# A change to a kernel

A Trainium2 kernel in raw Bass. Each change is traced through the code before it is run; then its result is given, and at the end why.

## The inputs

From the reference program:

~~~python
D_MODEL = 1024
BATCH = 1
SEQ = 1024
DEPTH = 1
N_HEADS = 8
HEAD_DIM = 64
ATTN_WIDTH = N_HEADS * HEAD_DIM
CONV_CH = D_MODEL - ATTN_WIDTH
IN_COLS = 2 * CONV_CH + 3 * ATTN_WIDTH
CONV_WIDTH = 31
ROT_DIM = HEAD_DIM // 4
ROPE_THETA = 500000.0
DILATED_PATTERNS = ((128, 1), (512, 4), (2048, 16))
N_EXPERTS = 32
TOP_K = 4
D_FF = D_MODEL
SWIGLU_LIMIT = 7.0
SWIGLU_ALPHA = 1.702
MOE_BLOCK = 128
NORM_EPS = 1e-6
kernel_name = "hybrid_conv_dilated_attn_moe_adaln"
F32 = jnp.float32
_drawn_inputs = setup_inputs
def setup_inputs(seed: int = 0) -> dict:
    key = jax.random.key(seed)
    ks = jax.random.split(key, 24)
    def nrm(k, shape, scale):
        return jax.random.normal(k, shape, F32) * scale
    x = nrm(ks[0], (BATCH, SEQ, D_MODEL), 1.0)
    c = nrm(ks[1], (BATCH, D_MODEL), 1.0)
    positions = (jax.random.randint(ks[2], (BATCH, 1), 0, 4096, dtype=jnp.int32)
                 + jnp.arange(SEQ, dtype=jnp.int32)[None, :])
    return {
        "x": x,
        "c": c,
        "positions": positions,
        "w_ada": nrm(ks[3], (DEPTH, D_MODEL, 6 * D_MODEL), 0.5 * D_MODEL ** -0.5),
        "b_ada": nrm(ks[4], (DEPTH, 6 * D_MODEL), 0.02),
        "g_mix": 1.0 + nrm(ks[5], (DEPTH, D_MODEL), 0.05),
        "w_in": nrm(ks[6], (DEPTH, D_MODEL, IN_COLS), D_MODEL ** -0.5),
        "conv_w": nrm(ks[7], (DEPTH, CONV_WIDTH, 1, CONV_CH), CONV_WIDTH ** -0.5),
        "conv_b": nrm(ks[8], (DEPTH, CONV_CH), 0.02),
        "conv_ln_g": 1.0 + nrm(ks[9], (DEPTH, CONV_CH), 0.05),
        "conv_ln_b": nrm(ks[10], (DEPTH, CONV_CH), 0.02),
        "w_out": nrm(ks[11], (DEPTH, D_MODEL, D_MODEL), D_MODEL ** -0.5),
        "g_ffn": 1.0 + nrm(ks[12], (DEPTH, D_MODEL), 0.05),
        "w_router": nrm(ks[13], (DEPTH, D_MODEL, N_EXPERTS), D_MODEL ** -0.5),
        "b_router": nrm(ks[14], (DEPTH, N_EXPERTS), 0.01),
        "w_gu": nrm(ks[15], (DEPTH, N_EXPERTS, D_MODEL, 2 * D_FF), D_MODEL ** -0.5),
        "b_gu": nrm(ks[16], (DEPTH, N_EXPERTS, 2 * D_FF), 0.02),
        "w_down": nrm(ks[17], (DEPTH, N_EXPERTS, D_FF, D_MODEL), D_FF ** -0.5),
        "b_down": nrm(ks[18], (DEPTH, N_EXPERTS, D_MODEL), 0.02),
        "g_final": 1.0 + nrm(ks[19], (D_MODEL,), 0.05),
    }
def setup_inputs(seed=0):
    import zlib
    import numpy as np
    out = dict(_drawn_inputs(seed))
    spreads = {}
    factors = {'g_mix': 3.934,
     'conv_b': 6.215,
     'conv_ln_g': 4.508,
     'conv_ln_b': 21.65,
     'b_router': 13.891,
     'b_gu': 8.0,
     'b_down': 24.442,
     'g_ffn': 2.859}
    for name, (base, spread) in spreads.items():
        noise = np.random.default_rng([zlib.crc32(name.encode()), seed]).standard_normal(out[name].shape)
        drawn = base * np.exp(spread * noise) if base else spread * noise
        out[name] = __import__('jax').numpy.asarray(drawn.astype(out[name].dtype))
    for name, factor in factors.items():
        out[name] = (out[name] * factor).astype(out[name].dtype)
    return out
~~~

## The kernel

This version passes the check below. Parts that the changes do not touch are left out, as marked.

~~~python
import math
from contextlib import ExitStack
import numpy as np
import concourse.bass as bass
from concourse import mybir
F32 = mybir.dt.float32
BF16 = mybir.dt.bfloat16
I32 = mybir.dt.int32
U32 = mybir.dt.uint32
ALU = mybir.AluOpType
ACT = mybir.ActivationFunctionType
AX_X = mybir.AxisListType.X
P = 128
T = 1024
TT = T // P
D = 1024
KD = D // P
HALF = 512
CH = 512
CT = CH // P
TAPS = 31
PADDED = T + TAPS - 1
HEADS = 8
HD = 64
ROT = 16
THETA = 500000.0
QT = HEADS * HD // P
NE = 32
TOPK = 4
LIMIT = 7.0
ALPHA = 1.702
EPS = 1e-6
PIECE = 256
SLOTS = 256
WIDTHS = tuple(range(64, SLOTS + 1, 32))
CLASSES = len(WIDTHS)
MORE = 16
VISITS = NE + MORE
NEVER = 8192.0
RING = 12
RING1 = 8
BIG = 1e30
FT = D // P
LINKS_PER_VISIT = 7
ROUND = 12582912.0
TWO_PI_A = 6.28125
TWO_PI_B = float(np.float32(round((2 * math.pi - 6.28125) * 2**20) / 2**20))
TWO_PI_C = float(2 * math.pi - TWO_PI_A - TWO_PI_B)
class Chain:
    def __init__(self, engine, sem):
        self.engine, self.sem, self.count, self.base = engine, sem, 0, 0
    def loop(self, turn, per):
        self.start, self.per = self.count, per
        self.base = turn * per
    def end(self, times):
        assert self.count - self.start == self.per, (self.count - self.start, self.per)
        self.base = (times - 1) * self.per
    def mark(self, ins):
        self.count += 1
        ins.then_inc(self.sem, 1)
    def wait(self):
        self.engine.wait_ge(self.sem, self.base + self.count)
    def __call__(self, ins):
        self.mark(ins)
        self.wait()
def decoder_layer(nc, x, c, positions, w_ada, b_ada, g_mix, w_in, conv_w, conv_b, conv_ln_g, conv_ln_b,
                  w_out, g_ffn, w_router, b_router, w_gu, b_gu, w_down, b_down, g_final, out):
    ctx = ExitStack()
    with ctx:
        def sb(name, shape, dt=F32):
            return ctx.enter_context(nc.sbuf_tensor(name, shape, dt))
        def sem(name):
            return ctx.enter_context(nc.semaphore(name))
        xn_rows = nc.dram_tensor("xn_rows", (T, D), F32).ap()
        sum_rows = nc.dram_tensor("sum_rows", (T + SLOTS, D), F32).ap()
        ring = sb("ring", [P, RING, KD, PIECE])
        high = ring[:, RING1:RING].rearrange("p s k n -> p (s k n)")
        qT = high[:, 0:QT * T].rearrange("p (f t) -> p f t", f=QT)
        kT = high[:, QT * T:2 * QT * T].rearrange("p (f t) -> p f t", f=QT)
        at_h = 0
        at_u = at_h + KD * T
        at_y = at_u + CT * PADDED
        at_v = at_y + CT * T
        at_trig = at_v + TT * HALF
        at_mask = at_trig + 2 * T
        arena = sb("arena", [P, at_mask + T])
        def part(start, size, **dims):
            view = arena[:, start:start + size]
            if dims:
                (name, n), = dims.items()
                view = view.rearrange(f"p ({name} n) -> p {name} n", **{name: n})
            return view
# ... lines 93 to 113 left out
        h2T = [part(at_v + i * D, D, k=KD) for i in range(2)]
        acc_sb = [part(at_v + 2 * D + i * D, D) for i in range(2)]
        square = part(at_trig, D)
        b_down_sb = arena[0:NE, at_trig + D:at_trig + 2 * D]
        gate2_b = part(at_u + 2 * D, D)
        g_cols = part(at_u + 3 * D, TT * NE * 4).bitcast(BF16).rearrange("p (t e n) -> p t e n", t=TT, e=NE)
        gates = part(at_mask, TT * NE, t=TT)
        place = part(at_mask + TT * NE, TT * NE, t=TT)
        g_rest = part(at_mask + 2 * TT * NE, TT * NE, t=TT)
        is_before = part(at_y, MORE * NE, o=MORE)
        more_before = part(at_y + MORE * NE, MORE * NE, o=MORE)
        xT = part(at_v, KD * SLOTS, k=KD)
        got = [part(at_v + 2 * D + b * D, D) for b in range(2)]
        actT = part(at_y, FT * SLOTS, k=FT)
        yT = part(at_y + FT * SLOTS, KD * SLOTS, k=KD)
        y_nat = [part(at_h + b * D, D) for b in range(2)]
        onehot = part(at_h + 2 * D, TT * SLOTS // 2).bitcast(BF16).rearrange("p (t n) -> p t n", t=TT)
        g_buf, u_buf, s_buf, t_buf = (part(at_h + 3 * D + i * 2 * SLOTS, 2 * SLOTS, k=2) for i in range(4))
        fin = part(at_u, 4 * D, t=4)
        fin_square = part(at_y, D)
        g_fin_b = part(at_v, D)
# ... lines 135 to 140 left out
        C_ADA, C_MIX, C_FFN, C_CB, C_LG, C_LB = 8, 56, 64, 72, 76, 80
        conv_cols = sb("conv_cols", [P, TAPS * CT])
        bgu = sb("bgu", [P, NE, 2 * FT])
# ... lines 144 to 182 left out
        bias_e = sb("bias_e", [P, 2 * FT])
# ... lines 184 to 186 left out
        look = sb("look", [P, 2, 2])
        here = sb("here", [P, 2, 2])
# ... lines 189 to 195 left out
        v_int = sb("v_int", [P, 2, VISITS + 1], I32)
        o_tmp = sb("o_tmp", [P, 4, MORE])
        n_vis = sb("n_vis", [P, 1], I32)
        bank = [ctx.enter_context(nc.psum_tensor(f"bank{i}", [P, HALF], F32)) for i in range(4)]
        wide = [ctx.enter_context(nc.psum_tensor(f"wide{i}", [P, 2 * HALF], F32)) for i in range(2)]
        def half(i):
            return bank[i][:, :] if i < 4 else wide[(i - 4) // 2][:, (i % 2) * HALF:(i % 2 + 1) * HALF]
        list_ps = half(7)[:, 0:16].rearrange("p (b n) -> p b n", b=2)
        names = """small_loaded consts_made idents_made iotas_made chain_pool chain_dve
# ... lines 205 to 209 left out
            gate2_loaded b_down_loaded mixed mix_read x1_made ssq2_made rstd2_made xn_made xn_turned h2_low h2_high
            logits_summed top_made exp4_made picked_made gatesT_made bd_summed bd_read acc_made
            placed counted settles tables_ready zeros_made
            list_made list_summed gather_ready gathered_a gathered_b x2_turned x2_made
            pair_summed g_made pair_read t_made s_made act_made y_summed y_copied y_turned y_made
            scattered_a scattered_b g_final_loaded fin_ssq fin_rstd fin_made""".split()
        S = {n: sem(n) for n in names}
        dense_loaded = [sem(f"dense_loaded{i}") for i in range(RING1)]
        x_loaded = [sem(f"x_loaded{t}") for t in range(TT)]
        x_back = [sem(f"x_back{b}") for b in range(2)]
        xn_stored = [sem(f"xn_stored{b}") for b in range(2)]
        acc_stored = [sem(f"acc_stored{b}") for b in range(2)]
        fin_loaded = [sem(f"fin_loaded{b}") for b in range(4)]
        fin_stored = [sem(f"fin_stored{b}") for b in range(4)]
        piece_loaded = [sem(f"piece_loaded{i}") for i in range(RING)]
        def columns(w, first):
            return w[:, first:first + PIECE].rearrange("(k p) n -> p k n", p=P)
        def rows(v, n=P):
            return v.rearrange("(q p) -> q p", p=n)
        dense = [(columns(w_ada, i * PIECE), "mod_summed", i + 1) for i in range(8)]
        AG = len(dense)
        dense += [(columns(w_in, first), "ag_summed", used)
                  for first, used in ((0, 7), (CH, 8), (PIECE, 15), (CH + PIECE, 16))]
        QK = len(dense)
# ... lines 234 to 237 left out
        dense += [(columns(w_ada, (20 + i) * PIECE), "gates_summed", 5 + i) for i in range(4)]
        OUT = len(dense)
        dense += [(columns(w_out, i * PIECE), "mixed", TT) for i in range(4)]
        def dense_piece(n):
            return ring[:, n % RING1]
        def ring_slot(i):
            return (i + 6) % RING
        block = ctx.enter_context(nc.Block())
        @block.sync
        def _(sp):
            for t in range(TT):
                sp.dma_start(x_in[:, t, :], x[t * P:(t + 1) * P, :]).then_inc(x_loaded[t], 16)
            for n, (src, _, _) in enumerate(dense):
                if n >= RING1:
                    sp.wait_ge(S[dense[n - RING1][1]], dense[n - RING1][2])
                sp.dma_start(dense_piece(n), src).then_inc(dense_loaded[n % RING1], 16)
            def expert_piece(e, i):
                w, first = (w_gu, (i // 2) * PIECE + (i % 2) * D) if i < 8 else (w_down, (i - 8) * PIECE)
                return w[bass.ds(e, 1), :, first:first + PIECE].rearrange("a (k p) n -> p (a k) n", p=P)
            for i in range(RING):
                slot = ring_slot(i)
                if slot < RING1:
                    last = max(n for n in range(len(dense)) if n % RING1 == slot)
                    sp.wait_ge(S[dense[last][1]], dense[last][2])
                else:
                    sp.wait_ge(S["scored"], TT * HEADS)
                sp.dma_start(ring[:, slot], expert_piece(0, i)).then_inc(piece_loaded[i], 16)
            sp.wait_ge(S["tables_ready"], 1)
            with sp.Fori(1, VISITS) as v:
                cls = sp.value_load(v_int[0:1, 1, bass.ds(v, 1)], min_val=0, max_val=CLASSES)
                with sp.If(cls > 0):
                    e = sp.value_load(v_int[0:1, 0, bass.ds(v, 1)], min_val=0, max_val=NE - 1)
                    for i in range(RING):
                        if i < 8:
                            sp.wait_ge(S["pair_summed"], v * FT + (2 * (i // 2 + 1) - FT))
                        else:
                            sp.wait_ge(S["y_summed"], v * KD + (2 * (i - 7) - KD))
                        sp.dma_start(ring[:, ring_slot(i)], expert_piece(e, i)).then_inc(piece_loaded[i], 16)
            for t in range(TT):
                sp.wait_ge(S["fin_made"], t + 1)
                sp.dma_start(out[t * P:(t + 1) * P, :], fin[:, t % 4, :]).then_inc(fin_stored[t % 4], 16)
            for b in range(4):
                sp.wait_ge(fin_stored[b], 16 * TT // 4)
        @block.gpsimd
        def _(pool):
            link = Chain(pool, S["chain_pool"])
            G = nc.gpsimd
            def diagonal(m, view, value, base, pattern):
                link(G.affine_select(out=view, in_=view, compare_op=ALU.not_equal, fill=value, base=base, pattern=pattern,
                                     channel_multiplier=1))
# ... lines 288 to 313 left out
            def rsqrt_mean(t, sums, mean, result, ready, done):
                pool.wait_ge(S[ready], t + 1)
                link(G.tensor_scalar(mean[:, t:t + 1], sums[:, t:t + 1], 1.0 / D, EPS, ALU.mult, ALU.add))
                G.tensor_tensor(result[:, t:t + 1], mean[:, t:t + 1], minus_half[:, :], ALU.pow).then_inc(S[done], 1)
            for t in range(TT):
                rsqrt_mean(t, ssq, mean_sq, rstd, "ssq_made", "rstd_made")
            def reload(t):
                pool.dma_start(x_again[:, t % 2, :], x[t * P:(t + 1) * P, :]).then_inc(x_back[t % 2], 16)
# ... lines 322 to 354 left out
            def settle(before=None):
                if before is not None:
                    pool.wait_ge(S["settles"], before)
                G.tensor_tensor(settled[:, :], minus_half[0:1, :], minus_half[0:1, :], ALU.add).then_inc(S["settles"], 1)
            def gather(n, before=None):
                pool.wait_ge(S["gather_ready"], n + 1)
                settle(before)
                for b, done in enumerate(("gathered_a", "gathered_b")):
                    pool.indirect_dma_start(got[b], None, xn_rows, bass.IndirectOffsetOnAxis(ap=gather_i[:, b:b + 1], axis=0),
                                            bounds_check=T - 1, oob_is_err=False).then_inc(S[done], 16)
            def scatter(n):
                for b, done in enumerate(("scattered_a", "scattered_b")):
                    pool.wait_ge(S["y_made"], n * 4 + (2 * b + 2))
                    settle(n * 3 + (b + 1))
                    pool.indirect_dma_start(sum_rows, bass.IndirectOffsetOnAxis(ap=scatter_i[:, b:b + 1], axis=0), y_nat[b], None,
                                            bounds_check=T + SLOTS - 1, oob_is_err=True, compute_op=ALU.add).then_inc(S[done], 16)
            gather(0)
            with pool.Fori(0, VISITS) as v:
                cls = pool.value_load(v_int[0:1, 1, bass.ds(v, 1)], min_val=0, max_val=CLASSES)
                with pool.If(cls > 0):
                    scatter(v)
                    gather(v + 1, v * 3 + 3)
            n = pool.value_load(n_vis[0:1, 0:1], min_val=NE, max_val=VISITS)
            scatter(n)
            pool.wait_ge(S["scattered_a"], n * 16 + 32)
            settle(n * 3 + 3)
            pool.wait_ge(S["scattered_b"], n * 16 + 32)
# ... lines 382 to 391 left out
        def _(act):
            A = nc.scalar
# ... lines 394 to 453 left out
            def copy_attn(qt):
                act.wait_ge(S["attn_turned"], qt + 1)
                A.copy(attnT[:, :, qt * P:(qt + 1) * P], half(3).rearrange("p (f t) -> p f t", f=QT)).then_inc(S["attn_made"], 1)
            ITEMS = TT * HEADS
# ... lines 458 to 484 left out
            def turn_x(n):
                for k in range(KD):
                    if k % 2 == 0:
                        act.wait_ge(S["x2_turned"], n * 4 + (k // 2 + 1))
                    ins = A.activation(xT[:, k, :], wide[0][:, (k % 4) * SLOTS:(k % 4 + 1) * SLOTS], ACT.Identity,
                                       scale=scale2[:, k:k + 1], bias=mod2[:, k:k + 1])
                    if k % 2:
                        ins.then_inc(S["x2_made"], 1)
            act.wait_ge(S["tables_ready"], 1)
            for m in range(2):
                A.copy(yT[:, m, 0:1], yT[:, m, 1:2]).then_inc(S["y_copied"], 1)
            turn_x(0)
            with act.Fori(0, VISITS) as v:
                cls = act.value_load(v_int[0:1, 1, bass.ds(v, 1)], min_val=0, max_val=CLASSES)
                with act.If(cls > 0):
                    for j in range(FT):
                        act.wait_ge(S["g_made"], v * FT + (j + 1))
                        A.activation(s_buf[:, j % 2, :], g_buf[:, j % 2, :], ACT.Sigmoid, scale=ALPHA).then_inc(S["s_made"], 1)
                    turn_x(v + 1)
                    for m in range(KD):
                        act.wait_ge(S["y_summed"], v * KD + (m + 1))
                        A.copy(yT[:, m, :], half(6 + m % 2)[:, 0:SLOTS]).then_inc(S["y_copied"], 1)
            for t in range(TT):
                act.wait_ge(fin_loaded[t % 4], 16 * (t // 4 + 1))
                if t >= 1:
# ... lines 510 to 512 left out
        def _(dve):
            link = Chain(dve, S["chain_dve"])
            V = nc.vector
# ... lines 516 to 640 left out
            ITEMS = TT * HEADS
# ... lines 642 to 759 left out
            link(V.tensor_copy(g_cols[:, :, :, 5], g_rest))
            for b in range(2):
                dve.wait_ge(acc_stored[b], 16 * TT // 2)
            for buf in (got[0], got[1], part(at_y, 4 * D)):
                V.memset(buf, 0.0)
            V.tensor_copy(here[:, 0, :], slot_id[:, :])
            link(V.memset(wide[1][:, :], 0.0))
            for ps in bank:
                V.memset(ps[:, :], 0.0).then_inc(S["pair_read"], 1)
            dve.wait_ge(S["pair_read"], 4)
            V.memset(o_tmp[:, 3, :], 0.0).then_inc(S["tables_ready"], 1)
            def write_list(n):
                e = dve.value_load(v_int[0:1, 0, bass.ds(n, 1)], min_val=0, max_val=NE - 1)
                V.tensor_copy(g_e[:, :, :], g_cols[:, :, bass.ds(e, 1), :].rearrange("p t a n -> p t (a n)"))
                link(V.tensor_scalar(place_e[:, :], place[:, :, bass.ds(e, 1)].rearrange("p t a -> p (t a)"),
                                     v_tab[:, 2, bass.ds(n, 1)], None, ALU.subtract))
                for t in range(TT):
                    ins = V.tensor_scalar(onehot[:, t, :], iota_b[:, :], place_e[:, t:t + 1], None, ALU.is_equal)
                ins.then_inc(S["list_made"], 1)
            def read_list(n):
                dve.wait_ge(S["list_summed"], n + 1)
                link(V.tensor_copy(list_sb[:, :, :], list_ps))
                V.tensor_tensor(look[:, 0, :], list_sb[:, :, 0], list_sb[:, :, 1], ALU.add)
                V.tensor_tensor(list_sb[:, :, 6], slot_id[:, :], list_sb[:, :, 2], ALU.mult)
                link(V.tensor_tensor(look[:, 1, :], list_sb[:, :, 3], list_sb[:, :, 4], ALU.add))
                V.tensor_tensor(list_sb[:, :, 7], slot_id[:, :], list_sb[:, :, 6], ALU.subtract)
                link(V.tensor_tensor(look[:, 1, :], look[:, 1, :], list_sb[:, :, 5], ALU.add))
                link(V.tensor_tensor(look[:, 0, :], look[:, 0, :], list_sb[:, :, 7], ALU.add))
                V.tensor_copy(gather_i[:, :], look[:, 0, :]).then_inc(S["gather_ready"], 1)
            def shift_lists(v):
                dve.wait_ge(S["scattered_a"], v * 16 + 16)
                dve.wait_ge(S["scattered_b"], v * 16 + 16)
                V.tensor_copy(scatter_i[:, :], here[:, 0, :])
                link(V.tensor_copy(gone_g[:, :], here[:, 1, :]))
            def y_out(n):
                for i in range(4):
                    b, h = i // 2, i % 2
                    dve.wait_ge(S["y_turned"], n * 4 + (i + 1))
                    hs = slice(h * HALF, (h + 1) * HALF)
                    V.scalar_tensor_tensor(out=y_nat[b][:, hs], in0=half(4 + h), scalar=gone_g[:, b:b + 1], in1=gate2_b[:, hs],
                                           op0=ALU.mult, op1=ALU.mult).then_inc(S["y_made"], 1)
            def finish_pair(v, j):
                dve.wait_ge(S["s_made"], v * FT + (j + 1))
                dve.wait_ge(S["t_made"], v * FT + (j + 1))
                V.tensor_tensor(actT[:, j, :], t_buf[:, j % 2, :], s_buf[:, j % 2, :], ALU.mult).then_inc(S["act_made"], 1)
            write_list(0)
            read_list(0)
            with dve.Fori(0, VISITS) as v:
                cls = dve.value_load(v_int[0:1, 1, bass.ds(v, 1)], min_val=0, max_val=CLASSES)
                with dve.If(cls > 0):
                    link.loop(v, LINKS_PER_VISIT)
                    e = dve.value_load(v_int[0:1, 0, bass.ds(v, 1)], min_val=0, max_val=NE - 1)
                    shift_lists(v)
                    V.tensor_copy(here[:, :, :], look[:, :, :])
                    link(V.tensor_copy(bias_e[:, :], bgu[:, bass.ds(e, 1), :].rearrange("p a j -> p (a j)")))
                    write_list(v + 1)
                    for j in range(FT):
                        if j == 2:
                            y_out(v)
                        if j == 4:
                            read_list(v + 1)
                        ps = bank[j % 4]
                        dve.wait_ge(S["pair_summed"], v * FT + (j + 1))
                        V.tensor_scalar(g_buf[:, j % 2, :], ps[:, 0:SLOTS], bias_e[:, j:j + 1], LIMIT, ALU.add,
                                        ALU.min).then_inc(S["g_made"], 1)
                        V.tensor_scalar(u_buf[:, j % 2, :], ps[:, SLOTS:2 * SLOTS], bias_e[:, FT + j:FT + j + 1], LIMIT + 1,
                                        ALU.add, ALU.min).then_inc(S["pair_read"], 1)
                        if j >= 1:
                            finish_pair(v, j - 1)
                        dve.wait_ge(S["pair_read"], v * FT + (j + 5))
                        V.scalar_tensor_tensor(out=t_buf[:, j % 2, :], in0=u_buf[:, j % 2, :], scalar=1.0 - LIMIT, in1=g_buf[:, j % 2, :],
                                               op0=ALU.max, op1=ALU.mult).then_inc(S["t_made"], 1)
                    finish_pair(v, FT - 1)
            n = dve.value_load(n_vis[0:1, 0:1], min_val=NE, max_val=VISITS)
            link.end(n)
            shift_lists(n)
# ... lines 836 to 842 left out
        def _(pe):
            M = nc.tensor
            def piece(n):
                pe.wait_ge(dense_loaded[n % RING1], 16 * (n // RING1 + 1))
                return dense_piece(n)
            def product(ps, pairs):
                pairs = list(pairs)
                for i, (w, m) in enumerate(pairs):
                    ins = M.matmul(ps, w, m, start=i == 0, stop=i == len(pairs) - 1)
                return ins
# ... lines 853 to 867 left out
            def mod_rows(first):
                for i in range(4):
                    w = piece(first + i)
                    product(wide[0][:, i * PIECE:(i + 1) * PIECE], ((c_bc[:, k, :], w[:, k, :]) for k in range(KD))).then_inc(S["gates_summed"], 1)
# ... lines 872 to 930 left out
            ITEMS = TT * HEADS
# ... lines 932 to 1019 left out
            def make_list(n):
                pe.wait_ge(S["list_made"], n + 1)
                for b in range(2):
                    ins = product(list_ps[:, b, :], ((onehot[:, t, b * P:(b + 1) * P], g_e[:, t, :]) for t in range(TT)))
                ins.then_inc(S["list_summed"], 1)
            def turn_x(n, first):
                pe.wait_ge(S["gathered_a"], n * 16 + 16)
                pe.wait_ge(S["gathered_b"], n * 16 + 16)
                for q in range(4):
                    if q >= 2:
                        pe.wait_ge(S["x2_made"], n * 4 + (q - 1))
                    elif not first:
                        pe.wait_ge(S["y_made"], n * 4 + (q - 1))
                    for k in (2 * q, 2 * q + 1):
                        for b in range(2):
                            at = (k % 4) * SLOTS + b * P
                            ins = M.transpose(wide[0][:, at:at + P], got[b][:, k * P:(k + 1) * P], ident[:, :])
                    ins.then_inc(S["x2_turned"], 1)
            def turn_y(n):
                pe.wait_ge(S["y_copied"], n * KD + 2)
                pe.wait_ge(S["x2_made"], n * 4 + 4)
                for i in range(4):
                    b, h = i // 2, i % 2
                    if i >= 2:
                        pe.wait_ge(S["y_made"], n * 4 + (i - 1))
                    for m in range(4):
                        ins = M.transpose(half(4 + h)[:, m * P:(m + 1) * P], yT[:, 4 * h + m, b * P:(b + 1) * P], ident[:, :])
                    ins.then_inc(S["y_turned"], 1)
            def visit(v, n):
                for j in range(FT):
                    if j == 0:
                        pe.wait_ge(S["x2_made"], v * 4 + 4)
                    if j == 2:
                        turn_y(v)
                    if j == 4:
                        make_list(v + 1)
                    if j % 2 == 0:
                        pe.wait_ge(piece_loaded[j], v * 16 + 16)
                        pe.wait_ge(piece_loaded[j + 1], v * 16 + 16)
                    pe.wait_ge(S["pair_read"], v * FT + (j + 1))
                    for half_p in range(2):
                        w = ring[:, ring_slot(2 * (j // 2) + half_p)]
                        ins = product(bank[j % 4][:, half_p * SLOTS:half_p * SLOTS + n],
                                      ((w[:, k, (j % 2) * P:(j % 2 + 1) * P], xT[:, k, 0:n]) for k in range(KD)))
                    ins.then_inc(S["pair_summed"], 1)
                turn_x(v + 1, False)
                pe.wait_ge(S["act_made"], v * FT + FT)
                for m in range(KD):
                    if m % 2 == 0:
                        pe.wait_ge(piece_loaded[8 + m // 2], v * 16 + 16)
                    pe.wait_ge(S["y_copied"], v * KD + (m + 1))
                    if m == 1:
                        pe.wait_ge(S["gather_ready"], v + 2)
                    w = ring[:, ring_slot(8 + m // 2)]
                    product(half(6 + m % 2)[:, 0:n],
                            ((w[:, k, (m % 2) * P:(m % 2 + 1) * P], actT[:, k, 0:n]) for k in range(FT))).then_inc(S["y_summed"], 1)
            pe.wait_ge(S["tables_ready"], 1)
            make_list(0)
            turn_x(0, True)
# ... lines 1079 to 1085 left out
_IN = ("x", "c", "positions", "w_ada", "b_ada", "g_mix", "w_in", "conv_w", "conv_b", "conv_ln_g", "conv_ln_b", "w_out", "g_ffn",
       "w_router", "b_router", "w_gu", "b_gu", "w_down", "b_down", "g_final")
_SHAPES = {"x": (T, D), "w_ada": (D, 6 * D), "w_in": (D, 2 * CH + 3 * HEADS * HD), "w_out": (D, D), "w_router": (D, NE),
           "w_gu": (NE, D, 2 * D), "w_down": (NE, D, D), "b_down": (NE, D)}
def kernel(**inputs):
# ... lines 1091 to 1094 left out
    for name in _IN:
# ... lines 1096 to 1098 left out
        views.append(nc.dram_tensor(f"in_{name}", a.shape, mybir.dt.from_np(a.dtype), kind="ExternalInput").ap())
    out = nc.dram_tensor("out", (T, D), F32, kind="ExternalOutput").ap()
# ... lines 1101 to 1104 left out
~~~

## The check

Each version is built for the chip and then run in the instruction-level simulator with its race detector on. The run must end, and the outputs must be finite and agree with the reference within bounds. A version can fail by a data race, a semaphore race, a deadlock, NaN or inf, wrong values, a read of memory that it has not written, or a refusal by the build. The simulator fills memory that was never written with NaN and refuses most reads of bytes that still belong to an earlier tile.

## Change 1, to the kernel above

~~~diff
--- before.py
+++ after.py
@@ -4,6 +4,7 @@
 import concourse.bass as bass
 from concourse import mybir
 F32 = mybir.dt.float32
+F32R = mybir.dt.float32r
 BF16 = mybir.dt.bfloat16
 I32 = mybir.dt.int32
 U32 = mybir.dt.uint32
@@ -37,10 +38,15 @@
 MORE = 16
 VISITS = NE + MORE
 NEVER = 8192.0
-RING = 12
-RING1 = 8
+PIECES = 12
+RING = 8
+RAW = 4
+UNIT = 128
+UNITS = PIECES * PIECE // UNIT
+PAIRS = 8
 BIG = 1e30
 FT = D // P
+FEW = 128
 LINKS_PER_VISIT = 7
 ROUND = 12582912.0
 TWO_PI_A = 6.28125
@@ -52,6 +58,8 @@
     def loop(self, turn, per):
         self.start, self.per = self.count, per
         self.base = turn * per
+    def again(self):
+        self.count = self.start
     def end(self, times):
         assert self.count - self.start == self.per, (self.count - self.start, self.per)
         self.base = (times - 1) * self.per
@@ -73,19 +81,27 @@
             return ctx.enter_context(nc.semaphore(name))
         xn_rows = nc.dram_tensor("xn_rows", (T, D), F32).ap()
         sum_rows = nc.dram_tensor("sum_rows", (T + SLOTS, D), F32).ap()
-        ring = sb("ring", [P, RING, KD, PIECE])
-        high = ring[:, RING1:RING].rearrange("p s k n -> p (s k n)")
-        qT = high[:, 0:QT * T].rearrange("p (f t) -> p f t", f=QT)
-        kT = high[:, QT * T:2 * QT * T].rearrange("p (f t) -> p f t", f=QT)
+        with ExitStack() as dense_only:
+            ring = dense_only.enter_context(nc.sbuf_tensor("ring", [P, RING, KD, PIECE], F32))
+            qk = dense_only.enter_context(nc.sbuf_tensor("qk", [P, 2, QT, T], F32))
+            first_part = dense_only.enter_context(nc.sbuf_tensor("first_part", [P, KD * T], F32))
+        qT, kT = qk[:, 0], qk[:, 1]
+        raw = sb("raw", [P, RAW, KD, PIECE])
+        w_hi = sb("w_hi", [P, PAIRS, KD, UNIT], F32R)
+        w_lo = sb("w_lo", [P, PAIRS, KD, UNIT], F32R)
+        x_hi = sb("x_hi", [P, KD, SLOTS], F32R)
+        x_lo = sb("x_lo", [P, KD, SLOTS], F32R)
+        act_hi = sb("act_hi", [P, FT, SLOTS], F32R)
+        act_lo = sb("act_lo", [P, FT, SLOTS], F32R)
         at_h = 0
         at_u = at_h + KD * T
         at_y = at_u + CT * PADDED
         at_v = at_y + CT * T
         at_trig = at_v + TT * HALF
         at_mask = at_trig + 2 * T
-        arena = sb("arena", [P, at_mask + T])
+        arena = sb("arena", [P, at_mask + T - at_u])
         def part(start, size, **dims):
-            view = arena[:, start:start + size]
+            view = first_part[:, start:start + size] if start < at_u else arena[:, start - at_u:start - at_u + size]
             if dims:
                 (name, n), = dims.items()
                 view = view.rearrange(f"p ({name} n) -> p {name} n", **{name: n})
@@ -114,7 +130,7 @@
         h2T = [part(at_v + i * D, D, k=KD) for i in range(2)]
         acc_sb = [part(at_v + 2 * D + i * D, D) for i in range(2)]
         square = part(at_trig, D)
-        b_down_sb = arena[0:NE, at_trig + D:at_trig + 2 * D]
+        b_down_sb = arena[0:NE, at_trig + D - at_u:at_trig + 2 * D - at_u]
         gate2_b = part(at_u + 2 * D, D)
         g_cols = part(at_u + 3 * D, TT * NE * 4).bitcast(BF16).rearrange("p (t e n) -> p t e n", t=TT, e=NE)
         gates = part(at_mask, TT * NE, t=TT)
@@ -122,13 +138,12 @@
         g_rest = part(at_mask + 2 * TT * NE, TT * NE, t=TT)
         is_before = part(at_y, MORE * NE, o=MORE)
         more_before = part(at_y + MORE * NE, MORE * NE, o=MORE)
-        xT = part(at_v, KD * SLOTS, k=KD)
+        xT = part(at_u, KD * SLOTS, k=KD)
+        y_nat = [part(at_v + b * D, D) for b in range(2)]
         got = [part(at_v + 2 * D + b * D, D) for b in range(2)]
-        actT = part(at_y, FT * SLOTS, k=FT)
-        yT = part(at_y + FT * SLOTS, KD * SLOTS, k=KD)
-        y_nat = [part(at_h + b * D, D) for b in range(2)]
-        onehot = part(at_h + 2 * D, TT * SLOTS // 2).bitcast(BF16).rearrange("p (t n) -> p t n", t=TT)
-        g_buf, u_buf, s_buf, t_buf = (part(at_h + 3 * D + i * 2 * SLOTS, 2 * SLOTS, k=2) for i in range(4))
+        yT = part(at_y, KD * SLOTS, k=KD)
+        g_buf, u_buf, s_buf, t_buf = (part(at_y + KD * SLOTS + i * 2 * SLOTS, 2 * SLOTS, k=2) for i in range(4))
+        onehot = part(at_trig, TT * SLOTS // 2).bitcast(BF16).rearrange("p (t n) -> p t n", t=TT)
         fin = part(at_u, 4 * D, t=4)
         fin_square = part(at_y, D)
         g_fin_b = part(at_v, D)
@@ -210,18 +225,18 @@
             gate2_loaded b_down_loaded mixed mix_read x1_made ssq2_made rstd2_made xn_made xn_turned h2_low h2_high
             logits_summed top_made exp4_made picked_made gatesT_made bd_summed bd_read acc_made
             placed counted settles tables_ready zeros_made
-            list_made list_summed gather_ready gathered_a gathered_b x2_turned x2_made
-            pair_summed g_made pair_read t_made s_made act_made y_summed y_copied y_turned y_made
+            list_made list_summed gather_ready gathered_a gathered_b x2_turned x2_made x_hi_made x_lo_made
+            w_hi_made w_lo_dve w_lo_pool pair_summed g_made pair_read t_made s_made p_made act_made y_summed y_copied y_turned y_made
             scattered_a scattered_b g_final_loaded fin_ssq fin_rstd fin_made""".split()
         S = {n: sem(n) for n in names}
-        dense_loaded = [sem(f"dense_loaded{i}") for i in range(RING1)]
+        dense_loaded = [sem(f"dense_loaded{i}") for i in range(RING)]
         x_loaded = [sem(f"x_loaded{t}") for t in range(TT)]
         x_back = [sem(f"x_back{b}") for b in range(2)]
         xn_stored = [sem(f"xn_stored{b}") for b in range(2)]
         acc_stored = [sem(f"acc_stored{b}") for b in range(2)]
         fin_loaded = [sem(f"fin_loaded{b}") for b in range(4)]
         fin_stored = [sem(f"fin_stored{b}") for b in range(4)]
-        piece_loaded = [sem(f"piece_loaded{i}") for i in range(RING)]
+        raw_loaded = [sem(f"raw_loaded{i}") for i in range(RAW)]
         def columns(w, first):
             return w[:, first:first + PIECE].rearrange("(k p) n -> p k n", p=P)
         def rows(v, n=P):
@@ -238,41 +253,54 @@
         dense += [(columns(w_ada, (20 + i) * PIECE), "gates_summed", 5 + i) for i in range(4)]
         OUT = len(dense)
         dense += [(columns(w_out, i * PIECE), "mixed", TT) for i in range(4)]
-        def dense_piece(n):
-            return ring[:, n % RING1]
-        def ring_slot(i):
-            return (i + 6) % RING
+        def dense_slot(n):
+            return (n + 2) % RING
+        def piece_of(u):
+            return (2 * (u // 4) + u % 2, (u // 2) % 2) if u < 2 * FT else (8 + (u - 2 * FT) // 2, u % 2)
+        def on_pool(u):
+            return u % 4 == 3
+        def made_dve(u):
+            return u + 1 - (u + 1) // 4
+        def made_pool(u):
+            return (u + 1) // 4
+        def unit_raw(u):
+            i, h = piece_of(u)
+            return raw[:, i % RAW, :, h * UNIT:(h + 1) * UNIT]
+        DVE_UNITS, POOL_UNITS = made_dve(UNITS - 1), made_pool(UNITS - 1)
+        few_classes = WIDTHS.index(FEW) + 1
         block = ctx.enter_context(nc.Block())
         @block.sync
         def _(sp):
             for t in range(TT):
                 sp.dma_start(x_in[:, t, :], x[t * P:(t + 1) * P, :]).then_inc(x_loaded[t], 16)
             for n, (src, _, _) in enumerate(dense):
-                if n >= RING1:
-                    sp.wait_ge(S[dense[n - RING1][1]], dense[n - RING1][2])
-                sp.dma_start(dense_piece(n), src).then_inc(dense_loaded[n % RING1], 16)
+                if n >= RING:
+                    sp.wait_ge(S[dense[n - RING][1]], dense[n - RING][2])
+                sp.dma_start(ring[:, dense_slot(n)], src).then_inc(dense_loaded[n % RING], 16)
             def expert_piece(e, i):
                 w, first = (w_gu, (i // 2) * PIECE + (i % 2) * D) if i < 8 else (w_down, (i - 8) * PIECE)
                 return w[bass.ds(e, 1), :, first:first + PIECE].rearrange("a (k p) n -> p (a k) n", p=P)
-            for i in range(RING):
-                slot = ring_slot(i)
-                if slot < RING1:
-                    last = max(n for n in range(len(dense)) if n % RING1 == slot)
-                    sp.wait_ge(S[dense[last][1]], dense[last][2])
-                else:
-                    sp.wait_ge(S["scored"], TT * HEADS)
-                sp.dma_start(ring[:, slot], expert_piece(0, i)).then_inc(piece_loaded[i], 16)
+            for i in range(RAW):
+                last = max(n for n in range(len(dense)) if dense_slot(n) == i)
+                sp.wait_ge(S[dense[last][1]], dense[last][2])
+                sp.dma_start(raw[:, i], expert_piece(0, i)).then_inc(raw_loaded[i], 16)
+            def load(v, e, i):
+                old = (i - RAW) % PIECES
+                last = max(u for u in range(UNITS) if piece_of(u)[0] == old)
+                sp.wait_ge(S["w_lo_dve"], v * DVE_UNITS + made_dve(last))
+                if on_pool(last):
+                    sp.wait_ge(S["w_lo_pool"], v * POOL_UNITS + made_pool(last))
+                sp.dma_start(raw[:, i % RAW], expert_piece(e, i)).then_inc(raw_loaded[i % RAW], 16)
             sp.wait_ge(S["tables_ready"], 1)
-            with sp.Fori(1, VISITS) as v:
+            with sp.Fori(0, VISITS) as v:
                 cls = sp.value_load(v_int[0:1, 1, bass.ds(v, 1)], min_val=0, max_val=CLASSES)
                 with sp.If(cls > 0):
                     e = sp.value_load(v_int[0:1, 0, bass.ds(v, 1)], min_val=0, max_val=NE - 1)
-                    for i in range(RING):
-                        if i < 8:
-                            sp.wait_ge(S["pair_summed"], v * FT + (2 * (i // 2 + 1) - FT))
-                        else:
-                            sp.wait_ge(S["y_summed"], v * KD + (2 * (i - 7) - KD))
-                        sp.dma_start(ring[:, ring_slot(i)], expert_piece(e, i)).then_inc(piece_loaded[i], 16)
+                    for i in range(RAW, PIECES):
+                        load(v, e, i)
+                    following = sp.value_load(v_int[0:1, 0, bass.ds(v + 1, 1)], min_val=0, max_val=NE - 1)
+                    for i in range(RAW):
+                        load(v, following, i)
             for t in range(TT):
                 sp.wait_ge(S["fin_made"], t + 1)
                 sp.dma_start(out[t * P:(t + 1) * P, :], fin[:, t % 4, :]).then_inc(fin_stored[t % 4], 16)
@@ -356,6 +384,14 @@
                 if before is not None:
                     pool.wait_ge(S["settles"], before)
                 G.tensor_tensor(settled[:, :], minus_half[0:1, :], minus_half[0:1, :], ALU.add).then_inc(S["settles"], 1)
+            def split_low(v, u):
+                pool.wait_ge(S["w_hi_made"], v * UNITS + (u + 1))
+                G.tensor_tensor(w_lo[:, u % PAIRS], unit_raw(u), w_hi[:, u % PAIRS], ALU.subtract).then_inc(S["w_lo_pool"], 1)
+            def split_act(v, j, width):
+                pool.wait_ge(S["p_made"], v * FT + (j + 1))
+                link(G.tensor_copy(act_hi[:, j, 0:width], t_buf[:, j % 2, 0:width]))
+                G.tensor_tensor(act_lo[:, j, 0:width], t_buf[:, j % 2, 0:width], act_hi[:, j, 0:width],
+                                ALU.subtract).then_inc(S["act_made"], 1)
             def gather(n, before=None):
                 pool.wait_ge(S["gather_ready"], n + 1)
                 settle(before)
@@ -369,11 +405,29 @@
                     pool.indirect_dma_start(sum_rows, bass.IndirectOffsetOnAxis(ap=scatter_i[:, b:b + 1], axis=0), y_nat[b], None,
                                             bounds_check=T + SLOTS - 1, oob_is_err=True, compute_op=ALU.add).then_inc(S[done], 16)
             gather(0)
+            for u in range(PAIRS):
+                if on_pool(u):
+                    split_low(0, u)
             with pool.Fori(0, VISITS) as v:
                 cls = pool.value_load(v_int[0:1, 1, bass.ds(v, 1)], min_val=0, max_val=CLASSES)
-                with pool.If(cls > 0):
-                    scatter(v)
-                    gather(v + 1, v * 3 + 3)
+                link.loop(v, FT)
+                for width, holds in ((FEW, (cls > 0) & (cls <= few_classes)), (SLOTS, cls > few_classes)):
+                    link.again()
+                    with pool.If(holds):
+                        for j in range(FT):
+                            if j == 3:
+                                scatter(v)
+                            if j == 5:
+                                gather(v + 1, v * 3 + 3)
+                            if j >= 1:
+                                split_act(v, j - 1, width)
+                            for u in (2 * j + PAIRS, 2 * j + PAIRS + 1):
+                                if on_pool(u):
+                                    split_low(v, u)
+                        split_act(v, FT - 1, width)
+                        for u in range(PAIRS):
+                            if on_pool(u):
+                                split_low(v + 1, u)
             n = pool.value_load(n_vis[0:1, 0:1], min_val=NE, max_val=VISITS)
             scatter(n)
             pool.wait_ge(S["scattered_a"], n * 16 + 32)
@@ -490,20 +544,33 @@
                                        scale=scale2[:, k:k + 1], bias=mod2[:, k:k + 1])
                     if k % 2:
                         ins.then_inc(S["x2_made"], 1)
+                act.wait_ge(S["x2_made"], n * 4 + 4)
+                A.copy(x_hi[:, :, :], xT[:, :, :]).then_inc(S["x_hi_made"], 1)
+            def split_high(v, u):
+                i = piece_of(u)[0]
+                act.wait_ge(raw_loaded[i % RAW], v * (16 * PIECES // RAW) + 16 * (i // RAW + 1))
+                A.copy(w_hi[:, u % PAIRS], unit_raw(u)).then_inc(S["w_hi_made"], 1)
             act.wait_ge(S["tables_ready"], 1)
             for m in range(2):
                 A.copy(yT[:, m, 0:1], yT[:, m, 1:2]).then_inc(S["y_copied"], 1)
-            turn_x(0)
+            for u in range(PAIRS):
+                split_high(0, u)
+                if u == PAIRS // 2 - 1:
+                    turn_x(0)
             with act.Fori(0, VISITS) as v:
                 cls = act.value_load(v_int[0:1, 1, bass.ds(v, 1)], min_val=0, max_val=CLASSES)
-                with act.If(cls > 0):
-                    for j in range(FT):
-                        act.wait_ge(S["g_made"], v * FT + (j + 1))
-                        A.activation(s_buf[:, j % 2, :], g_buf[:, j % 2, :], ACT.Sigmoid, scale=ALPHA).then_inc(S["s_made"], 1)
-                    turn_x(v + 1)
-                    for m in range(KD):
-                        act.wait_ge(S["y_summed"], v * KD + (m + 1))
-                        A.copy(yT[:, m, :], half(6 + m % 2)[:, 0:SLOTS]).then_inc(S["y_copied"], 1)
+                for width, holds in ((FEW, (cls > 0) & (cls <= few_classes)), (SLOTS, cls > few_classes)):
+                    with act.If(holds):
+                        for j in range(FT):
+                            act.wait_ge(S["g_made"], v * FT + (j + 1))
+                            A.activation(s_buf[:, j % 2, 0:width], g_buf[:, j % 2, 0:width], ACT.Sigmoid, scale=ALPHA).then_inc(S["s_made"], 1)
+                            split_high(v, 2 * j + PAIRS)
+                            split_high(v, 2 * j + PAIRS + 1)
+                        turn_x(v + 1)
+                        for m in range(KD):
+                            act.wait_ge(S["y_summed"], v * KD + (m + 1))
+                            A.copy(yT[:, m, 0:width], half(6 + m % 2)[:, 0:width]).then_inc(S["y_copied"], 1)
+                            split_high(v + 1, m)
             for t in range(TT):
                 act.wait_ge(fin_loaded[t % 4], 16 * (t // 4 + 1))
                 if t >= 1:
@@ -760,7 +827,7 @@
             link(V.tensor_copy(g_cols[:, :, :, 5], g_rest))
             for b in range(2):
                 dve.wait_ge(acc_stored[b], 16 * TT // 2)
-            for buf in (got[0], got[1], part(at_y, 4 * D)):
+            for buf in (got[0], got[1], part(at_y, KD * SLOTS)):
                 V.memset(buf, 0.0)
             V.tensor_copy(here[:, 0, :], slot_id[:, :])
             link(V.memset(wide[1][:, :], 0.0))
@@ -798,38 +865,60 @@
                     hs = slice(h * HALF, (h + 1) * HALF)
                     V.scalar_tensor_tensor(out=y_nat[b][:, hs], in0=half(4 + h), scalar=gone_g[:, b:b + 1], in1=gate2_b[:, hs],
                                            op0=ALU.mult, op1=ALU.mult).then_inc(S["y_made"], 1)
-            def finish_pair(v, j):
+            def finish_pair(v, j, width):
                 dve.wait_ge(S["s_made"], v * FT + (j + 1))
                 dve.wait_ge(S["t_made"], v * FT + (j + 1))
-                V.tensor_tensor(actT[:, j, :], t_buf[:, j % 2, :], s_buf[:, j % 2, :], ALU.mult).then_inc(S["act_made"], 1)
+                V.tensor_tensor(t_buf[:, j % 2, 0:width], t_buf[:, j % 2, 0:width], s_buf[:, j % 2, 0:width],
+                                ALU.mult).then_inc(S["p_made"], 1)
+            def split_low(v, u):
+                if not on_pool(u):
+                    dve.wait_ge(S["w_hi_made"], v * UNITS + (u + 1))
+                    V.tensor_tensor(w_lo[:, u % PAIRS], unit_raw(u), w_hi[:, u % PAIRS], ALU.subtract).then_inc(S["w_lo_dve"], 1)
+            def split_x(n):
+                dve.wait_ge(S["x_hi_made"], n + 1)
+                V.tensor_tensor(x_lo[:, :, :], xT[:, :, :], x_hi[:, :, :], ALU.subtract).then_inc(S["x_lo_made"], 1)
             write_list(0)
             read_list(0)
+            for u in range(PAIRS):
+                split_low(0, u)
+                if u == PAIRS // 2 - 1:
+                    split_x(0)
             with dve.Fori(0, VISITS) as v:
                 cls = dve.value_load(v_int[0:1, 1, bass.ds(v, 1)], min_val=0, max_val=CLASSES)
-                with dve.If(cls > 0):
-                    link.loop(v, LINKS_PER_VISIT)
-                    e = dve.value_load(v_int[0:1, 0, bass.ds(v, 1)], min_val=0, max_val=NE - 1)
-                    shift_lists(v)
-                    V.tensor_copy(here[:, :, :], look[:, :, :])
-                    link(V.tensor_copy(bias_e[:, :], bgu[:, bass.ds(e, 1), :].rearrange("p a j -> p (a j)")))
-                    write_list(v + 1)
-                    for j in range(FT):
-                        if j == 2:
-                            y_out(v)
-                        if j == 4:
-                            read_list(v + 1)
-                        ps = bank[j % 4]
-                        dve.wait_ge(S["pair_summed"], v * FT + (j + 1))
-                        V.tensor_scalar(g_buf[:, j % 2, :], ps[:, 0:SLOTS], bias_e[:, j:j + 1], LIMIT, ALU.add,
-                                        ALU.min).then_inc(S["g_made"], 1)
-                        V.tensor_scalar(u_buf[:, j % 2, :], ps[:, SLOTS:2 * SLOTS], bias_e[:, FT + j:FT + j + 1], LIMIT + 1,
-                                        ALU.add, ALU.min).then_inc(S["pair_read"], 1)
-                        if j >= 1:
-                            finish_pair(v, j - 1)
-                        dve.wait_ge(S["pair_read"], v * FT + (j + 5))
-                        V.scalar_tensor_tensor(out=t_buf[:, j % 2, :], in0=u_buf[:, j % 2, :], scalar=1.0 - LIMIT, in1=g_buf[:, j % 2, :],
-                                               op0=ALU.max, op1=ALU.mult).then_inc(S["t_made"], 1)
-                    finish_pair(v, FT - 1)
+                link.loop(v, LINKS_PER_VISIT)
+                for width, holds in ((FEW, (cls > 0) & (cls <= few_classes)), (SLOTS, cls > few_classes)):
+                    link.again()
+                    with dve.If(holds):
+                        e = dve.value_load(v_int[0:1, 0, bass.ds(v, 1)], min_val=0, max_val=NE - 1)
+                        shift_lists(v)
+                        V.tensor_copy(here[:, :, :], look[:, :, :])
+                        link(V.tensor_copy(bias_e[:, :], bgu[:, bass.ds(e, 1), :].rearrange("p a j -> p (a j)")))
+                        write_list(v + 1)
+                        for j in range(FT):
+                            if j == 2:
+                                y_out(v)
+                            if j == 4:
+                                read_list(v + 1)
+                            ps = bank[j % 4]
+                            dve.wait_ge(S["pair_summed"], v * FT + (j + 1))
+                            V.tensor_scalar(g_buf[:, j % 2, 0:width], ps[:, 0:width], bias_e[:, j:j + 1], LIMIT, ALU.add,
+                                            ALU.min).then_inc(S["g_made"], 1)
+                            V.tensor_scalar(u_buf[:, j % 2, 0:width], ps[:, SLOTS:SLOTS + width], bias_e[:, FT + j:FT + j + 1], LIMIT + 1,
+                                            ALU.add, ALU.min).then_inc(S["pair_read"], 1)
+                            if j >= 1:
+                                finish_pair(v, j - 1, width)
+                            if j >= 2:
+                                dve.wait_ge(S["act_made"], v * FT + (j - 1))
+                            dve.wait_ge(S["pair_read"], v * FT + (j + 5))
+                            V.scalar_tensor_tensor(out=t_buf[:, j % 2, 0:width], in0=u_buf[:, j % 2, 0:width], scalar=1.0 - LIMIT,
+                                                   in1=g_buf[:, j % 2, 0:width], op0=ALU.max, op1=ALU.mult).then_inc(S["t_made"], 1)
+                            split_low(v, 2 * j + PAIRS)
+                            split_low(v, 2 * j + PAIRS + 1)
+                        finish_pair(v, FT - 1, width)
+                        for m in range(PAIRS):
+                            split_low(v + 1, m)
+                            if m == 2:
+                                split_x(v + 1)
             n = dve.value_load(n_vis[0:1, 0:1], min_val=NE, max_val=VISITS)
             link.end(n)
             shift_lists(n)
@@ -843,8 +932,8 @@
         def _(pe):
             M = nc.tensor
             def piece(n):
-                pe.wait_ge(dense_loaded[n % RING1], 16 * (n // RING1 + 1))
-                return dense_piece(n)
+                pe.wait_ge(dense_loaded[n % RING], 16 * (n // RING + 1))
+                return ring[:, dense_slot(n)]
             def product(ps, pairs):
                 pairs = list(pairs)
                 for i, (w, m) in enumerate(pairs):
@@ -1045,34 +1134,35 @@
                     for m in range(4):
                         ins = M.transpose(half(4 + h)[:, m * P:(m + 1) * P], yT[:, 4 * h + m, b * P:(b + 1) * P], ident[:, :])
                     ins.then_inc(S["y_turned"], 1)
+            def unit_split(v, u):
+                if on_pool(u):
+                    pe.wait_ge(S["w_lo_pool"], v * POOL_UNITS + made_pool(u))
+                else:
+                    pe.wait_ge(S["w_lo_dve"], v * DVE_UNITS + made_dve(u))
+            def split_product(ps, u, hi, lo, n):
+                s = u % PAIRS
+                return product(ps, ((w[:, s, k, :], m[:, k, 0:n]) for k in range(KD) for w, m in ((w_hi, hi), (w_hi, lo), (w_lo, hi))))
             def visit(v, n):
                 for j in range(FT):
                     if j == 0:
-                        pe.wait_ge(S["x2_made"], v * 4 + 4)
+                        pe.wait_ge(S["x_lo_made"], v + 1)
                     if j == 2:
                         turn_y(v)
                     if j == 4:
                         make_list(v + 1)
-                    if j % 2 == 0:
-                        pe.wait_ge(piece_loaded[j], v * 16 + 16)
-                        pe.wait_ge(piece_loaded[j + 1], v * 16 + 16)
                     pe.wait_ge(S["pair_read"], v * FT + (j + 1))
                     for half_p in range(2):
-                        w = ring[:, ring_slot(2 * (j // 2) + half_p)]
-                        ins = product(bank[j % 4][:, half_p * SLOTS:half_p * SLOTS + n],
-                                      ((w[:, k, (j % 2) * P:(j % 2 + 1) * P], xT[:, k, 0:n]) for k in range(KD)))
+                        unit_split(v, 2 * j + half_p)
+                        ins = split_product(bank[j % 4][:, half_p * SLOTS:half_p * SLOTS + n], 2 * j + half_p, x_hi, x_lo, n)
                     ins.then_inc(S["pair_summed"], 1)
                 turn_x(v + 1, False)
                 pe.wait_ge(S["act_made"], v * FT + FT)
                 for m in range(KD):
-                    if m % 2 == 0:
-                        pe.wait_ge(piece_loaded[8 + m // 2], v * 16 + 16)
+                    unit_split(v, 2 * FT + m)
                     pe.wait_ge(S["y_copied"], v * KD + (m + 1))
                     if m == 1:
                         pe.wait_ge(S["gather_ready"], v + 2)
-                    w = ring[:, ring_slot(8 + m // 2)]
-                    product(half(6 + m % 2)[:, 0:n],
-                            ((w[:, k, (m % 2) * P:(m % 2 + 1) * P], actT[:, k, 0:n]) for k in range(FT))).then_inc(S["y_summed"], 1)
+                    split_product(half(6 + m % 2)[:, 0:n], 2 * FT + m, act_hi, act_lo, n).then_inc(S["y_summed"], 1)
             pe.wait_ge(S["tables_ready"], 1)
             make_list(0)
             turn_x(0, True)
~~~

### Trace

1. Hunks in order.
   - Constants: `RING` 8, `RAW` 4, `UNITS` 24, `PAIRS` 8, `FEW` 128; `Chain.again`.
   - SBUF: `ring`, `qk`, `first_part` are scoped; `raw`, `w_hi`, `w_lo`, `x_hi`, `x_lo`, `act_hi`, `act_lo` follow; the arena starts at `at_u`.
   - Arena: `xT`, `y_nat`, `yT`, `g_buf`..`t_buf`, `onehot` move.
   - Semaphores: `x_hi_made`, `x_lo_made`, `w_hi_made`, `w_lo_dve`, `w_lo_pool`, `p_made`, `raw_loaded`.
   - SP: rotated dense slots, raw loads.
   - Pool: `split_low`, `split_act`, a chained loop with two widths.
   - ACT: `split_high`, `x_hi`. DVE: widths, in-place product, `split_x`. PE: three-term products.

2. Space. The scoped tensors take 65536 + 32768 + 32768 = 131072 bytes per partition. The later ones take raw 32768, `w_hi` 32768, `w_lo` 32768 and four of 8192, also 131072. The arena is 15480 floats. The sum equals the old ring (98304) plus the old 23672-float arena (94688): 192992 both ways. No growth.

3. Does the overlay disturb dense data? `raw[i]` is 8 KiB and lies on ring slot i. SP waits for the last dense piece with `dense_slot(n) == i`, which closes raw. `w_hi` lies on slots 4 to 7 and is written by ACT after `tables_ready`, long after the dense products. `w_lo` lies on `qk`, needed only for scoring. `x_hi` to `act_lo` lie on `first_part`; some of its readers are left out, though the old expert phase already reused its first 5120 floats.

4. Arena overlaps. `xT` is at_u to at_u+2D and `gate2_b` starts at at_u+2D. `yT` takes at_y to at_y+2048 and the four buffers fill at_y+2048 to at_v. `y_nat` takes the first 2D of at_v and `got` the next. `onehot` needs 1024 floats at at_trig. These are disjoint. The memset at at_y now covers `yT` only; `g_buf`, `s_buf`, `t_buf` and `act_hi` are read at the width or smaller n that was written.

5. Narrow visits. `few_classes` is 3, the index of 128 plus one. Classes 1 to 3 mean at most 128 columns, and products use n. `turn_y` still reads all 256 columns of `yT`; the tail holds zeros or an older finite result, multiplied by `gone_g`, as stale PSUM tails were before. Uninitialised bytes do not enter.

6. Raw counts. Each visit loads every raw slot three times, 48. Visit 0 piece 0 waits for 16, pieces 4 and 8 for 32 and 48; visit 1 piece 0 waits for 64. `load` at i=5 reuses piece 1, units 1 and 3: `made_dve(3)` = 3 and `made_pool(3)` = 1 cover both. Piece 9 has units 18 and 19: 15 and 5. Totals are 18 and 6 per visit. A load cannot be issued before ACT's wait on the previous load passed, since `w_lo` follows `w_hi_made`. No semaphore mixing.

7. Slots of `w_hi` and `w_lo`. At j, ACT writes units 2j+8 and 2j+9 onto slots of 2j and 2j+1 after `g_made`, which follows `pair_summed` j+1. The last writes are units 22 and 23 at j=7. The next visit's unit m follows `y_summed` m+1, which ended unit 16+m. DVE and Pool wait on `w_hi_made`. Reuse is ordered.

8. Activation buffers. DVE writes `t_buf` at j after `act_made` reaches v*8+j-1, meaning Pool finished j-2. For j=0 of the next visit, PE's wait on `act_made` v*8+8 precedes the next `pair_summed`. `g_buf` at j follows `finish_pair(j-2)`, hence `s_made`. `x_hi` is rewritten after `x2_turned`, which PE produces after all pair products. TensorE's matmuls complete in program order by the Trainium skill's TensorE page, so the old reads are done.

9. Can the loop bodies lock? Pool at j=3 scatters, needing `y_made` from DVE at j=2; DVE at j=3 needs `act_made` 2, given at Pool j=1 and 2. Pool at j=5 gathers, needing DVE's `read_list` at j=4, which needs `act_made` only through 2 plus PE's list. DVE at j=6 needs `split_act(4)`, after that gather. At the visit's end, `split_high(v+1, m)` needs `y_summed`, PE needs `act_made` 8 from Pool's `split_act(7)`, and Pool needs only `p_made` 8 for it. Every chain moves forward.

10. Operands. Pool's new operands are all in SBUF, so its bar from PSUM is kept. The split keeps high×high, high×low and low×high, so precision is not an evident fault. The Trainium skill does not say more on float32r conversion by these engines.

11. The chain on Pool. `link.loop(v, FT)` sets `base = turn * per`, an expression in the loop variable. `again()` resets the Python count for each branch, and each executed visit makes 8 marks through `split_act`, so inside the loop the waits fit: visit 0 waits for start+1 to start+8, visit 1 for start+9 on.

12. What happens to that base after the loop? DVE has `link.end(n)`, which sets `(times - 1) * per`. Pool's printed tail is `n = pool.value_load(...)`, `scatter(n)` and the settles, with no `link.end(n)`. The left-out tail is unchanged by the diff; in the passing version Pool never called `loop`, so `self.per` did not exist and an `end` there could not have run. Pool's base therefore keeps v*8 after the loop.

13. Does Pool link again afterwards? Lines 382 to 391 are left out. `rsqrt_mean` takes `ready` and `done` as parameters, and the names `fin_ssq` and `fin_rstd` match the pair `ssq_made`/`rstd_made`, so a final call is indicated but not printed. After its wait on `ready` comes `link(G.tensor_scalar(...))`. With n visits executed, the first such mark brings `chain_pool` to start+8n+1. The wait asks for v*8+start+9. If v is left at 47, it asks for start+385; n=34 gives only start+273. Only n=48 would suffice, or none if v ends at 48. The fixed `Fori` runs 48 turns, while 1024*4 assignments over 32 experts average 128 per 256-slot visit, so few extra visits are likely and n stays well below 48.

14. Such a wait has no later incrementer, since Pool itself is stopped: `fin_rstd` stays low, `fin_made` never comes, and SP waits for ever. Other outcomes are a builder refusing v outside its loop, or a tail without links, which would pass.

15. Weighing: the buffers and counts close; the unclosed point is Pool's chain base after the visit loop, near-certain on every schedule if the tail calls `rsqrt_mean`. The forecast is a hang in the final normalisation, with a pass left open by the unseen tail.

Verdict before the run: it deadlocks (chance of passing: 24 in 100).

### Result

The version deadlocked.

~~~text
DeadlockException: Deadlock detected!
simulate(): machine quiescent with 14 timeline(s) still parked — deadlock:
  Core 0: PL waits for an instruction of its own.
  The program has branches, so an instruction said to be still to come may never run.
  Core 0: PL is stuck at I-877 (TensorTensor, kernel.py:345): chain_pool (Sem104) is 287 and must be >= 415. PL I-881 (TensorScalarPtr, kernel.py:344) would add 1, but comes 2 instructions after this wait, on the same engine; 6 more instructions would add to it.
  Core 0: PE is stuck 
~~~

## Trying a fix

Steps 12 to 14 found it. PL, the Pool, has `chain_pool` at 287 and needs 415: 128 too many, a whole number of 8-mark visits. The repair must supply `link.end(n)` after Pool's loop, as DVE has. The message is cut at PE.

~~~diff
--- before.py
+++ after.py
@@ -430,4 +430,5 @@
                                 split_low(v + 1, u)
             n = pool.value_load(n_vis[0:1, 0:1], min_val=NE, max_val=VISITS)
+            link.end(n)
             scatter(n)
             pool.wait_ge(S["scattered_a"], n * 16 + 32)
~~~

With `link.end(n)` the base is (n - 1) * 8 and the Python count is start + 8, so the first later mark waits for start + 8n + 1, exactly what has been added. Both branches make 8 marks, so the assertion holds. The visit loop already ran to its end. What stays open is the unseen rest of the final normalisation, the new arena overlaps there and the float32r accuracy, which the hang hid; a pass is likely. Chance of passing: 86 in 100.

The patched version passed the check.

The run confirms that the final chained waits now end and that no second fault hid behind them in this check; the patched version was not run on a chip. The patch cures the fault, since Pool's base now follows the visits really made. The lines that fill `n_vis` are left out; that it holds that number rests on DVE's chain and the other closing waits, which use the same n, and on the pass. It adds no wait and gives up no overlap and no part of the change. DVE already has `link.end(n)` at the same place, so no other printed loop needs it.

## Why change 1 failed

The rule is in `Chain`: `wait` asks for `self.base + self.count`, and after a loop in which turns were skipped that sum is right only once `end` has set `base` from the number of turns executed. Before the change Pool never called `loop`, so its `base` stayed 0 and its later chained waits were safe.

The wait is a real instruction on the engine, so by the code a chip would hang as well (not run). The Trainium skill's page on debugging hangs names unsatisfiable semaphore waits as a cause.

The trace in hindsight. The forecast was right. Step 12 decided it: "Pool's base therefore keeps v*8 after the loop". Step 13 rested on left-out lines for the final links and on a guess about visit numbers. The deadlock showed chained marks still to come on Pool, and the gap in its count fits a base left at a skipped turn: with v left at 47 the gap is 8 * (48 - n), and 128 gives n = 32. It also settled step 14's doubt whether the builder refuses v outside its loop. Steps 12 and 13 hold; the pass of the patched version bears them out, and step 15's judgement that the buffers and counts close agrees with it.

To carry over. When a chained semaphore counter is moved into a loop whose turns may be skipped, check that its base is reset to the number of turns really executed before the next chained wait on that engine, including helpers called after the loop.
